# A change to a kernel

A Trainium2 kernel in Tile. Each change is traced through the code before it is run; then its result is given, and at the end why.

## The inputs

From the reference program:

~~~python
D_MODEL = 1024
BATCH = 1
SEQ = 1024
DEPTH = 1
CHUNK = 64
HEAD_DIM = 64
MIX_WIDTH = D_MODEL
A_HEADS = (MIX_WIDTH // 2) // HEAD_DIM
A_KV_HEADS = 2
A_GROUP = A_HEADS // A_KV_HEADS
A_WINDOW = 128
A_BAND_CHUNKS = -(-A_WINDOW // CHUNK) + 1
B_HEADS = (MIX_WIDTH - A_HEADS * HEAD_DIM) // HEAD_DIM
B_LEFT_CHUNKS = 8
B_BAND_CHUNKS = B_LEFT_CHUNKS + 1
B_MAX_REL = 128
D_FF = 4 * D_MODEL
EPS = 1e-6
NEG_INF = -1e30
QA_W = A_HEADS * HEAD_DIM
KA_W = A_KV_HEADS * HEAD_DIM
QB_W = B_HEADS * HEAD_DIM
PROJ_W = QA_W + 2 * KA_W + 3 * QB_W
kernel_name = "hybrid_swa_sink_chunk_relpos_block"
_drawn_inputs = setup_inputs
def setup_inputs(seed: int = 0) -> dict:
    key = jax.random.key(seed)
    ks = jax.random.split(key, 13)
    f32 = jnp.float32
    def nrm(k, shape, scale):
        return jax.random.normal(k, shape, f32) * scale
    return {
        "x": nrm(ks[0], (BATCH, SEQ, D_MODEL), 1.0),
        "norm1_g": 1.0 + nrm(ks[1], (DEPTH, D_MODEL), 0.02),
        "w_in": nrm(ks[2], (DEPTH, D_MODEL, PROJ_W), D_MODEL ** -0.5),
        "sinks_a": nrm(ks[3], (DEPTH, A_HEADS), 0.5),
        "rel_bias_b": nrm(ks[4], (DEPTH, B_HEADS, 2 * B_MAX_REL + 1), 0.1),
        "out_norm_a_g": 1.0 + nrm(ks[5], (DEPTH, QA_W), 0.02),
        "out_norm_b_g": 1.0 + nrm(ks[6], (DEPTH, QB_W), 0.02),
        "w_out": nrm(ks[7], (DEPTH, MIX_WIDTH, D_MODEL), MIX_WIDTH ** -0.5),
        "norm2_g": 1.0 + nrm(ks[8], (DEPTH, D_MODEL), 0.02),
        "w_ff1": nrm(ks[9], (DEPTH, D_MODEL, D_FF), D_MODEL ** -0.5),
        "w_ff2": nrm(ks[10], (DEPTH, D_FF, D_MODEL), D_FF ** -0.5),
        "final_norm_g": 1.0 + nrm(ks[11], (D_MODEL,), 0.02),
    }
def setup_inputs(seed=0):
    import zlib
    import numpy as np
    out = dict(_drawn_inputs(seed))
    spreads = {}
    factors = {'out_norm_a_g': 5.267, 'out_norm_b_g': 5.081, 'norm2_g': 3.961, 'final_norm_g': 2.823}
    for name, (base, spread) in spreads.items():
        noise = np.random.default_rng([zlib.crc32(name.encode()), seed]).standard_normal(out[name].shape)
        drawn = base * np.exp(spread * noise) if base else spread * noise
        out[name] = __import__('jax').numpy.asarray(drawn.astype(out[name].dtype))
    for name, factor in factors.items():
        out[name] = (out[name] * factor).astype(out[name].dtype)
    return out
~~~

## The kernel

This version passes the check below. Parts that the changes do not touch are left out, as marked.

~~~python
from contextlib import ExitStack
import concourse.bass as bass
import concourse.tile as tile
from concourse import mybir
from concourse._compat import with_exitstack
from concourse.masks import make_identity
F32 = mybir.dt.float32
F32R = mybir.dt.float32r
I32 = mybir.dt.int32
F16 = mybir.dt.float16
AF = mybir.ActivationFunctionType
ALU = mybir.AluOpType
PSUM = bass.MemoryType.PSUM
DRAM = bass.MemoryType.DRAM
P = 128
SEQ = 1024
D = 1024
NK = D // P
TB = SEQ // P
HALF = 512
DFF = 4096
NQ = DFF // (4 * P)
HD = 64
EPS = 1e-6
NEG = -1e30
# ... lines 26 to 29 left out
TST = 3
LOW_COLS = 256
GQ = 2
# ... lines 33 to 42 left out
ROWS_FROM = 0.3
POOL_NORM = ((1, 0), (1, 1))
EARLY = 7
P_UP = 14
# ... lines 47 to 54 stand in the diff
def kernel_body(
    ctx: ExitStack,
    tc: tile.TileContext,
    x: bass.AP,
# ... lines 59 to 68 left out
    w_out: bass.AP,
# ... lines 70 to 74 left out
):
    nc = tc.nc
    cp = ctx.enter_context(tc.tile_pool(name="cp", bufs=1))
    main = ctx.enter_context(tc.tile_pool(name="main", bufs=1))
    cv = ctx.enter_context(tc.tile_pool(name="cv", bufs=1))
    small = ctx.enter_context(tc.tile_pool(name="small", bufs=4))
# ... lines 81 to 83 left out
    def page(shape, name, dt=F32R):
        return main.tile(shape, dt, tag="pg", bufs=NPAGES, name=name)
    def stage(shape, name, dt=F32):
        return main.tile(shape, dt, tag="ws", bufs=3, name=name)
# ... lines 88 to 99 left out
    ogc = cv.tile([P, 8], F32, name="ogc")
# ... lines 101 to 104 left out
    def load(dst, src, mark=False):
        ins = nc.sync.dma_start(dst, src)
        if last_load[0] is not None:
            dep = mybir.DependencyInfo(mybir.DependencyClass.NoSync, mybir.DependencyReason.DATA)
            tc.add_manual_dep(ins.ins, last_load[0], dep, reason="program order")
        if mark:
            last_load[0] = ins.ins.name
    pe_order = {"on": False, "last": None}
    def pe(ins):
        if pe_order["on"]:
            if pe_order["last"] is not None:
# ... lines 116 to 118 left out
    class InOrder:
        def __init__(self, engine):
            self.engine, self.last = engine, None
        def __getattr__(self, op):
            def issue(*args, **kw):
                ins = getattr(self.engine, op)(*args, **kw)
                if self.last is not None:
# ... lines 126 to 130 left out
    def after(ins, mark=None, key=None):
        if mark:
            turned[mark] = ins.ins.name
        elif key in turned:
            dep = mybir.DependencyInfo(mybir.DependencyClass.NoSync, mybir.DependencyReason.DATA)
            tc.add_manual_dep(ins.ins, turned.pop(key), dep, reason="program order")
# ... lines 137 to 140 left out
    def split_l(engine, lo, full, hi):
        return engine.tensor_tensor(lo, full, f(hi), ALU.subtract)
    def rstd(ss, n, width, name, r=None, then=None, scale=None, eps=None):
        if r is None:
# ... lines 145 to 148 left out
        scale = 1.0 / (4 * n) if scale is None else scale
        nc.scalar.activation(u, ss, AF.Sqrt, bias=eps4 if eps is None else eps, scale=scale)
        if then is not None:
            nc.scalar.activation(warm, u[:, :1], then, scale=0.0)
        nc.vector.tensor_scalar(w, ss, scale, EPS / 4 if eps is None else eps, ALU.mult, ALU.add)
# ... lines 154 to 166 left out
    def in_turn(key, ins):
        if key is not None:
            if key in last_act:
                dep = mybir.DependencyInfo(mybir.DependencyClass.NoSync, mybir.DependencyReason.DATA)
                tc.add_manual_dep(ins.ins, last_act[key], dep, reason="program order")
            last_act[key] = ins.ins.name
    def load_weight(src, shape, name, low_engine, cuts=1, pieces=1):
        st = stage(shape, f"st_{name}")
        w = [page(shape, f"w{hl}_{name}") for hl in range(2)]
        key = "o" if name[0] == "o" else None
        def steps():
            n = shape[1] // cuts
            for i in range(0, shape[1], n):
                load(st[:, i : i + n], src[:, i : i + n])
                for j in range(i, i + n, n // pieces):
                    c = slice(j, j + n // pieces)
                    in_turn(key, nc.scalar.activation(w[0][:, c], st[:, c], AF.Copy))
                    width = shape[2] if len(shape) > 2 else 1
                    short = min(n // pieces, LOW_COLS // width) if low_engine is nc.gpsimd else n // pieces
                    for k in range(j, j + n // pieces, short):
                        c = slice(k, k + short)
                        split_l(low_engine, w[1][:, c], st[:, c], w[0][:, c])
                yield
        if cuts > 1:
            return w, steps()
        for _ in steps():
            pass
        return w
# ... lines 195 to 200 stand in the diff
    def bits_of(top, name, least=-90):
        nc.vector.tensor_scalar(top, top, 2.0**least, None, ALU.max)
        e = small.tile([P, 1], F32, tag="e", bufs=2, name=f"e_{name}")
        nc.vector.tensor_scalar(e.bitcast(I32), top.bitcast(I32), 0xFF << 23, None, ALU.bitwise_and)
# ... lines 205 to 208 left out
    def root_of_bits(e):
        i = e.bitcast(I32)
        nc.vector.tensor_scalar(i, i, float(1 << 23), 0.5, ALU.add, ALU.mult)
        nc.vector.tensor_scalar(i, i, 0xFF << 23, None, ALU.bitwise_and)
        nc.vector.tensor_scalar(i, i, 1.0, float(63 << 23), ALU.mult, ALU.add)
# ... lines 214 to 222 stand in the diff
        nc.vector.tensor_reduce(top, spread, mybir.AxisListType.X, ALU.max)
        return bits_of(top, name, least)
    ap_ = ExitStack()
    sp_ = ExitStack()
    sp = sp_.enter_context(tc.tile_pool(name="sp", bufs=1))
# ... lines 228 to 233 left out
    topA = cv.tile([P, 2], F32, name="topA")
# ... lines 235 to 237 left out
    gains = cv.tile([P, 8], F32, name="gains_o")
    owdn = cv.tile([P, 2], F32, name="owdn")
    g1c = cv.tile([P, 8], F32, name="g1c")
    R1 = page([P, SEQ], "R1", F32)
    nT = [[[page([P, 2, HALF], f"nT{t}{hl}{g}") for g in range(4)] for hl in range(2)] for t in range(2)]
    xs = {}
    def split_xT(t, k, src, gain, act=nc.scalar, dve=nc.vector):
        hi, lo = (nT[t][hl][k // 2][:, k % 2] for hl in range(2))
        act.activation(hi, src, AF.Copy, scale=gain)
        dve.scalar_tensor_tensor(lo, src, gain, f(hi), ALU.mult, ALU.subtract)
# ... lines 248 to 253 left out
    def load_start():
        ws = {kind: [page([P, NK, P], f"w{hl}_{name}") for hl in range(2)] for kind, _, name, _ in first_three}
        act, dve = InOrder(nc.scalar), InOrder(nc.vector)
        def split_w(kind, p, src, high, wait=False):
            hi, lo = (w[:, 2 * p : 2 * p + 2] for w in ws[kind])
            src = src.rearrange("p (a b) -> p a b", a=2)
            if high is dve:
                high.tensor_copy(hi, src)
            else:
                high.activation(hi, src, AF.Copy)
# ... lines 264 to 270 left out
        w0 = sp.tile([P, D], F32, tag="xr", bufs=4, name="w0")
# ... lines 272 to 291 left out
    def token_scales(t):
        ss = small.tile([P, 4], F32, tag="ss4", name=f"ss1_{t}")
        for b in range(4):
            tb = 4 * t + b
            xr = sp.tile([P, D], F32, tag="xr", bufs=4, name=f"xr{tb}")
            load(xr, x[tb * P : (tb + 1) * P, :], True)
            nc.scalar.activation(xr, xr, AF.Square, accum_out=ss[:, b : b + 1])
        rstd(ss, D, 4, f"n1_{t}", r1[:, 4 * t : 4 * t + 4], AF.Exp if t else None)
    def scales_along(t):
# ... lines 301 to 303 left out
        nc.scalar.activation(R1[:, t * HALF : (t + 1) * HALF], tp, AF.Copy)
# ... lines 305 to 308 left out
    def place(acc, kind, name, dst, t, low_engine, st=None, rest=None):
# ... lines 310 to 313 left out
        if st is not None:
            pass
        elif name == "vA":
            st = page([P, 2, HALF], f"ts_{name}_{t}")
        else:
            st = main.tile([P, 2, HALF], F32R, tag="tst", bufs=TST, name=f"ts_{name}_{t}")
        c = slice(t * HALF, (t + 1) * HALF)
        if kind == "v":
            nc.vector.tensor_tensor(f(st[:, 0]), acc, R1[:, c], ALU.mult)
            nc.vector.tensor_reduce(
                topA[:, t : t + 1], f(st[:, 0]), mybir.AxisListType.X, ALU.max, apply_absolute_value=True
            )
            return lambda *where: turn_v(st, name, dst, t, *where)
        if kind[0] == "q":
            nc.vector.scalar_tensor_tensor(f(st[:, 1]), acc, HD**-0.5, R1[:, c], ALU.mult, ALU.mult)
        else:
            nc.vector.tensor_tensor(f(st[:, 1]), acc, R1[:, c], ALU.mult)
        nc.scalar.activation(st[:, 0], f(st[:, 1]), AF.Copy)
        split_l(low_engine, st[:, 1], f(st[:, 1]), st[:, 0])
        def copies(heads):
            for hl in range(2):
                for s in heads:
                    src = f(st[s * HD : (s + 1) * HD, hl])
                    if kind == "q":
                        last = nc.sync.dma_start(f(dst[s][hl * HD : (hl + 1) * HD, c]), src)
                    else:
                        for rep in range(2):
                            last = nc.sync.dma_start(f(dst[2 * hl + s][rep * HD : (rep + 1) * HD, c]), src)
            return last.ins.name
        if rest is None:
            return copies(range(2))
        rest.append(lambda: copies((1,)))
        return copies((0,))
    def turn_v(st, name, dst, t, psum, tag, bufs):
        tp = psum.tile([P, 4, 2, HD], F32, tag=tag, bufs=bufs, name=f"vt_{name}_{t}")
        for b in range(4):
            transpose(tp[:, b].rearrange("p a c -> p (a c)"), f(st[:, 0, b * P : (b + 1) * P]), ident)
# ... lines 351 to 354 left out
    def keys_b(acc, kind, name, dst, t, low_engine):
# ... lines 356 to 365 left out
        split = name == "qB3"
# ... lines 367 to 379 left out
    def values_b(acc, name, dst, t):
# ... lines 381 to 385 left out
        st = halves[name]
# ... lines 387 to 389 left out
        st = st.rearrange("p a b -> p (a b)")
        top, e, up, down = (small.tile([P, 1], F32, tag=f"v{i}", bufs=2, name=f"{i}_{name}") for i in ("top", "e", "up", "down"))
        nc.vector.tensor_reduce(top, st, mybir.AxisListType.X, ALU.max, apply_absolute_value=True)
# ... lines 393 to 418 left out
    def in_proj(c0, kind, name, dst, new, w=None, ts=range(2)):
# ... lines 420 to 422 left out
        for t in ts:
            acc = aps.tile([P, HALF], F32, tag="w", bufs=2, name=f"ip_{name}_{t}")
            for k in range(NK):
                project(acc, w, t, (k,))
                if k == NK - 1:
                    if t == 0 and new is not None:
# ... lines 429 to 440 left out
    KA, VA, Q = new_k("A"), new_v("A"), new_q("A0")
# ... lines 442 to 447 left out
    fb = page([P, 3, 2 * P], "b_A0", F32)
    load(fb[:, 2], dist)
# ... lines 450 to 452 left out
    load(psink, sinks.partition_broadcast(P))
    load(ogc, og)
    def first_acc(n, t):
        return sps.tile([P, HALF], F32, tag=f"ip{n}{t}", bufs=1, name=f"ip_{first_three[n][2]}_{t}")
    def first_place(n, t, acc):
        kind, _, name, dst = first_three[n]
        st = None
        if kind != "v":
            st = page([P, 2, HALF], f"ts_{name}_{t}") if t else sp.tile([P, 2, HALF], F32R, tag="xs", bufs=7, name=f"ts_{name}_{t}")
        return place(acc, kind, name, dst, t, nc.vector, st, rest if kind == "k" else None)
# ... lines 463 to 476 left out
    rest.pop()()
# ... lines 478 to 489 left out
    rest.pop()()
# ... lines 491 to 493 left out
    aps = ap_.enter_context(tc.tile_pool(name="aps", bufs=1, space=PSUM, reuse_waits="tile"))
    group_ps = [ExitStack()]
    group_ps.append(group_ps[0].enter_context(tc.tile_pool(name="psA", bufs=1, space=PSUM, reuse_waits="tile")))
    def banks_of_b():
        if group_ps[0] is not ap_:
            group_ps[0].close()
            group_ps[:] = [ap_, ap_.enter_context(tc.tile_pool(name="psB", bufs=1, space=PSUM, reuse_waits="tile"))]
        return group_ps[1]
    at = ap_.enter_context(tc.tile_pool(name="at", bufs=1, reuse_waits="tile"))
# ... lines 503 to 505 left out
    def pool_of_b():
        if not only_b:
            only_a.close()
            only_b.append(ap_.enter_context(tc.tile_pool(name="atB", bufs=1, reuse_waits="tile")))
        return only_b[0]
    bias_b = [at.tile([P, 5 * P], F32, name=f"b_B{s}") for s in range(2)]
# ... lines 512 to 516 left out
        return pool.tile([P, k * P], F32, tag="P", bufs=3, name=name)
    def window(kind, i):
        nb = min(i, 1 if kind == "A" else 4) + 1
# ... lines 520 to 533 left out
    def exponentials(kind, i, bias, init, S, pr, nm, sm):
        k0, n = window(kind, i)
        w = (2 if kind == "A" else 5) * P
# ... lines 537 to 543 left out
        nc.scalar.activation(pr, pr, AF.Exp, bias=nm, scale=-1.0, accum_out=sm)
        return k0, n, pr
    def stats(name):
        return [small.tile([P, 4], F32, tag=t, name=f"{t}_{name}") for t in ("nm", "sm", "rc")]
    def split_transposed(tp, T, lo, hi):
        after(nc.scalar.activation(T[:, 0, lo:hi], tp, AF.Copy), None, "ACT")
# ... lines 550 to 556 stand in the diff
            self.m = j if kind == "A" else 4 + j
            self.bias, self.out = [], {}
        def biases(self):
            if self.kind == "A" and self.j == 0:
                return first_bias
            if self.bias:
                return self.bias
# ... lines 564 to 570 stand in the diff
                nc.sync.dma_start(b, dist)
                nc.gpsimd.tensor_scalar(b, b, 2.0 ** -(h + 1), None, ALU.mult)
                self.bias.append(b)
            return self.bias
# ... lines 575 to 583 stand in the diff
            return self.out[t]
        def finish(self, t):
            by_act = self.kind == "B" and self.m < 7
            if not by_act:
                self.squares(t, by_act)
            Y = self.out[t]
            if self.y is None:
                y = page([P, 2, HALF], f"y{t}_{self.m}", F16)
            else:
                if t == 0:
                    self.y.append(page([P, 2, 2, HALF], f"y_{self.m}", F16))
                y = self.y[0][:, t]
            nc.scalar.activation(y[:, 0], Y, AF.Copy)
# ... lines 597 to 603 stand in the diff
            Y = self.out[t]
            c = slice(t * HALF, (t + 1) * HALF)
            if self.j == 0 and t == 0:
                sq[self.kind] = page([P, SEQ], f"sq{self.kind}", F32)
            acc = sq[self.kind][:, c]
            down = self.V[1] if self.kind == "B" else None
            if self.j == 0 and by_act:
                nc.scalar.activation(acc, Y, AF.Square, scale=down)
            elif self.j == 0:
                nc.gpsimd.tensor_tensor(acc, Y, Y, ALU.mult)
            elif self.m == 7 and t == 1:
                y2 = page([P, HALF], f"y2{t}_{self.m}", F32)
                nc.scalar.activation(y2, Y, AF.Square, scale=down)
                nc.vector.tensor_tensor(acc, acc, y2, ALU.add)
            else:
                y2 = page([P, HALF], f"y2{t}_{self.m}", F32)
                if self.kind == "B":
                    nc.scalar.activation(y2, Y, AF.Square, scale=down)
# ... lines 622 to 624 left out
    class UnitA:
        def __init__(self, pair, i0):
            self.pair, self.i0, self.name = pair, i0, f"A{pair.j}_{i0}"
# ... lines 628 to 632 left out
        def score(self, s):
# ... lines 634 to 639 left out
            for b in range(2):
                scores("A", self.i0 + b, p.Q[s], p.K[j // 2 :: 2], S[:, b : b + 1])
            for b in range(2):
                c = slice(2 * s + b, 2 * s + b + 1)
                self.P[b, s] = exponentials(
                    "A", self.i0 + b, p.biases()[s], nsink[:, h : h + 1],
# ... lines 646 to 650 left out
            for s in range(2):
                c = slice(2 * s, 2 * s + 2)
# ... lines 653 to 658 left out
        def turn(self, u):
            if group_ps[0] is ap_:
                tp = aps.tile([P, HALF], F32, tag="w", bufs=2, name=f"pt_{self.name}_{u}")
# ... lines 662 to 672 left out
        def apply(self, u):
            p = self.pair
            if u == 0:
                self.av = aps.tile([P, 2, 2, P], F32, tag="av", bufs=2, name=f"av_{self.name}")
# ... lines 677 to 690 left out
            c = slice(self.i0 % 4 * P, (self.i0 % 4 + 2) * P)
            v = lambda a: a.rearrange("p (a b) -> p a b", a=2)
            for s in range(2):
                y = v(ym[s * HD : (s + 1) * HD, c])
                nc.scalar.activation(y, self.av[HD:, :, s, :], AF.Copy, scale=upA[HD:])
                nc.vector.scalar_tensor_tensor(y, self.av[:HD, :, s, :], upA[:HD], y, ALU.mult, ALU.add)
            if self.i0 % 4 == 2:
                p.finish(self.i0 // 4)
    defer, pairs_b, ends = [], [], []
    class UnitB:
# ... lines 701 to 707 left out
        def score(self, b):
            p, h = self.pair, self.h
            if b == 0:
                self.nm, self.sm, self.rc = stats(self.name)
                banks_of_b()
                pool, cols = (pool_of_b(), 40) if self.t else (at, 20)
                self.G = pool.tile([P, cols, P], F16, tag=f"T16_{self.t}", bufs=2, name=f"G_{self.name}")
            c = slice(b, b + 1)
            S = group_ps[1].tile([P, 2, 512], F32, tag="S", bufs=2, name=f"S_{self.name}_{b}")
            pt = at.tile([P, 5 * P], F32, tag="P", bufs=3, name=f"P_{self.name}_{b}")
            scores("B", self.i0 + b, p.Q[self.s], p.K[self.s :: 2], S)
            if defer:
                defer.pop(0)[1]()
# ... lines 721 to 740 stand in the diff
            self.at[self.i0 + b] = (at - k0, n // P)
            at = (at - PLACES[self.t][b - b % 2 if self.t or b > 1 else 1]) * P
            return H[:, at : at + n], H[:, at + n : at + 2 * n], q, self.rc[:, b : b + 1]
        def upper(self, b0, H):
            c = slice(b0, b0 + 2)
            nc.vector.tensor_scalar(self.sm[:, c], self.sm[:, c], 2.0**-P_UP, None, ALU.mult)
            nc.vector.reciprocal(self.rc[:, c], self.sm[:, c])
            for b in (b0, b0 + 1):
                hi, _, q, rc = self.pieces(b, H)
                nc.scalar.activation(hi, q, AF.Copy, scale=rc)
        def lower(self, b0, H):
            for b in (b0, b0 + 1):
                hi, lo, q, rc = self.pieces(b, H)
                nc.vector.scalar_tensor_tensor(lo, q, rc, hi, ALU.mult, ALU.subtract)
            o = PLACES[self.t][b0 if self.t or b0 else 1]
# ... lines 756 to 761 stand in the diff
        def apply(self, kb):
            p = self.pair
            first, last = kb == self.kbs[0], kb == self.kbs[-1]
            if first:
                while any(q[0] is self for q in defer):
                    defer.pop(0)[1]()
                self.av = aps.tile([P, HALF], F32, tag="av", bufs=2, name=f"av_{self.name}")
# ... lines 769 to 782 left out
            ends.append(self.end)
        def end(self):
            p = self.pair
            y = p.rows(self.t)[self.s * HD : (self.s + 1) * HD]
            nc.scalar.activation(y, self.av[HD:], AF.Copy, scale=2.0**-Y_DOWN)
            nc.vector.scalar_tensor_tensor(y, self.av[:HD], 2.0**-Y_DOWN, y, ALU.mult, ALU.add)
# ... lines 789 to 816 stand in the diff
            matmul(ps[:, tb : tb + 1], sq[kind][:, tb * P : (tb + 1) * P], ones, start=True, stop=True)
        if kind == "B":
            return rstd(ps, HALF, TB, f"g{kind}", r)
        v, r, q = (small.tile([P, TB], F32, tag=f"{t}gA", bufs=1, name=f"{t}gA") for t in "vrq")
# ... lines 821 to 825 left out
            nc.gpsimd.tensor_scalar(q, q, -0.5, 1.5, ALU.mult, ALU.add)
            nc.gpsimd.tensor_tensor(r, r, q, ALU.mult)
        nc.vector.tensor_scalar(r, r, dnA, owdn[:, :1], ALU.mult, ALU.mult)
        return r
# ... lines 830 to 846 stand in the diff
        y = ys[q][:, tb // 4, :, tb % 4 * P : (tb % 4 + 1) * P]
        mm3(ps, (y[:, 0], y[:, 1]), [v[:, c] for v in ws[q]], q == 0, q == 3)
    class Filler:
# ... lines 850 to 852 left out
        def add(self, name, work, started=False):
            self.queue.append([name, work, started])
        def ready(self, n):
            for item in self.queue[:n]:
                if not item[2] and (item[0] != "out" or item is self.queue[0]):
# ... lines 858 to 864 left out
        def step(self):
            while self.queue:
# ... lines 867 to 870 left out
                except StopIteration:
                    self.queue.pop(0)
        def steps(self, n):
            self.due += n
            while self.due >= 1:
                self.due -= 1
                self.step()
        def finish(self, name):
            while any(q[0] == name for q in self.queue):
                self.step()
    def interleave(unit, nexts, n_fill, fill_first):
        rows = len(unit.second)
        at_row = NEXT_AT.get((rows, len(nexts)), [n * rows // len(nexts) for n in range(len(nexts))])
        done = 0
        for r, work in enumerate(unit.second):
            work()
            if fill_first:
                fill.steps(n_fill / rows)
            while done < len(nexts) and at_row[done] <= r:
# ... lines 890 to 893 left out
    def interleave_b(unit, nexts, n_fill):
        rows = len(unit.second)
# ... lines 896 to 899 left out
        for k, (at, kind, n) in enumerate(sorted(events)):
            fill.steps(n_fill * (at - spent))
            spent = at
            (unit.second if kind else nexts)[n]()
            if ends and (k == 0 or unit is units[-1][0] and k == len(events) - 1):
                ends.pop()()
        fill.steps(n_fill * (1 - spent))
        while defer and not todo:
            defer.pop(0)[1]()
    def out_proj_a():
        ys, ws = [], []
        for m in range(4):
            ws.append(out_weight(m))
# ... lines 913 to 918 stand in the diff
            for n in range(8):
                q, dh = (n // 2, n % 2) if tb == 0 else (n % 4, n // 4)
                c = slice(dh * HALF, (dh + 1) * HALF)
                if q == 0:
                    ps[dh] = aps.tile([P, HALF], F32, tag="w", bufs=2, name=f"op_A_{tb}_{dh}")
                out_proj_step(ps[dh], ys, ws, q, tb, c)
# ... lines 925 to 927 left out
                if q == 3:
                    o = main.tile([P, HALF], F32, tag="tst", bufs=TST, name=f"o{tb}_{dh}")
                    nc.scalar.activation(o, ps[dh], AF.Copy, scale=rA[:, tb : tb + 1])
# ... lines 931 to 934 left out
    units, y67 = [], [[], []]
    fill.add("A1", ahead_A1, True)
    for j in range(4):
        if j > 1:
            fill.add(f"A{j}", in_proj(QA0 + j * P, "q", f"qA{j}", Qs[j], new_q))
        pair = Pair("A", j, Qs[j], KA, VA)
        units += [(UnitA(pair, i0), f"A{j}", A_FILL) for i0 in range(0, TB, 2)]
    for j in range(4):
# ... lines 943 to 951 left out
        pairs_b.append(pair)
        units += [(UnitB(pair, s, t), f"B{j}", B_FILL[4 * j + 2 * t + s]) for t in range(2) for s in range(2)]
    fill.add("out", out_proj_a())
    ahead = []
    def look_ahead(n):
        while len(ahead) < n and todo:
            unit, name, _ = todo.pop(0)
            fill.finish(name)
            ahead.append(unit)
            yield from unit.first
    todo = list(units)
    ys, ws = [], []
    for n, piece in enumerate(look_ahead(LOOK_AHEAD)):
        piece()
        fill.steps(START_FILL)
        if n == 1:
# ... lines 968 to 987 stand in the diff
            interleave(unit, nexts, n_fill, ahead and ahead[-1].name[0] == "B")
        else:
            interleave_b(unit, nexts, n_fill)
    fill.finish("out")
    rB = small.tile([P, TB], F32, tag="rB", bufs=1, name="rB")
    ys[2:] = [y67[0][0], y67[1][0]]
# ... lines 994 to 1004 left out
    def page16(shape, name, alloc=None):
        return (alloc or page)(shape, name, F16)
    class Top:
        def __init__(self, name, slot, n):
            self.name, self.slot, self.n, self.count = name, slot, n, 0
            self.cols = small.tile([P, 8], F32, tag="tops", bufs=4, name=f"tops_{name}")
        def column(self):
            self.count += 1
            return self.cols[:, self.count - 1 : self.count]
# ... lines 1014 to 1018 left out
        def gather(self):
            assert self.count == self.n
            self.top = small.tile([P, 1], F32, tag="top", bufs=3, name=f"top_{self.name}")
            nc.vector.tensor_reduce(self.top, self.cols[:, : self.n], mybir.AxisListType.X, ALU.max)
        def spread(self):
            self.all = mps.tile([P, P], F32, tag="tp", bufs=2, name=f"all_{self.name}")
            transpose(self.all, self.top.to_broadcast([P, P]), ident)
        def write(self):
            queue[0].dma_start(tops[self.slot].rearrange("a p -> p a"), self.top)
# ... lines 1028 to 1030 left out
        def bits(self, least=-90):
            top = small.tile([P, 1], F32, tag="topall", bufs=3, name=f"topall_{self.name}")
            nc.vector.tensor_reduce(top, self.all, mybir.AxisListType.X, ALU.max)
            return bits_of(top, self.name, least)
        def bits_of_root(self, least):
            return root_of_bits(self.bits(2 * least))
    def pair_psum(name):
        return mps.tile([P, 2, HALF], F32, tag="ab", bufs=3, name=name)
    g2b = mp.tile([P, D], F32, tag="gb", name="g2b")
    nc.sync.dma_start(g2b, norm2_g.partition_broadcast(P))
    xdown, xscale, xeps = (scale_tile(t, "", 1) for t in ("xdown", "xscale", "xeps"))
    def scale_of_x():
        top = small.tile([P, 1], F32, tag="top", bufs=3, name="top_x")
        nc.vector.tensor_reduce(top, g2b, mybir.AxisListType.X, ALU.max, apply_absolute_value=True)
        e = bits_of(top, "x", -40)
# ... lines 1046 to 1048 left out
        nc.vector.tensor_scalar(xscale, xscale, 1.0 / (4 * D), None, ALU.mult)
    opb = {}
    def out_proj_b(tb, qs):
        if 0 in qs:
            opb[tb] = pair_psum(f"op_B_{tb}")
        for q in qs:
            for dh in range(2):
                out_proj_step(opb[tb][:, dh], ys, ws, q, tb, slice(dh * HALF, (dh + 1) * HALF))
            turn()
    rows = {}
    def residual(tb):
        h = hres[tb]
        ps = flat(opb.pop(tb))
# ... lines 1062 to 1064 left out
        return rstd(ss, D, 1, f"n2_{tb}", scale=xscale, eps=xeps)
    def rows2(tb, r=None):
        if r is None:
            r = residual(tb)
        h = hres.pop(tb)
# ... lines 1070 to 1072 left out
        else:
            rows[tb] = page([P, 2, HALF], f"n2_{tb}", F32)
# ... lines 1075 to 1077 left out
    def turn():
        if turns:
            for work in turns.pop(0):
                work()
    def part(n):
        return slice(n * 2 * P, (n + 1) * 2 * P)
# ... lines 1084 to 1090 left out
    def operand(p, n, g, src, engine):
# ... lines 1092 to 1094 left out
        nc.scalar.activation(hi, src, AF.Copy)
        engine.tensor_tensor(lo, src, hi, ALU.subtract)
    def first_half(d, n, g):
# ... lines 1098 to 1100 left out
        nc.scalar.activation(full, turned(0, d, n, g), AF.Copy)
        operand(1 + d, n, g, full, pool)
    def second_half(n, g):
        if g not in S:
            F[2, g] = page([P, 2, HALF], f"F2{g}", F32)
            S[g] = [(page if g else page2)([P, 2, HALF], f"S{i}_{g}", F32) for i in range(4)]
        a11, _, a22 = (F[d, g][:, :, part(n)] for d in range(3))
        nc.scalar.activation(a22, turned(1, 1, n, g), AF.Copy)
# ... lines 1109 to 1111 left out
        dve.tensor_tensor(s3, a11, a21, ALU.subtract)
# ... lines 1113 to 1122 left out
        turns.append([lambda f=f, a=a: f(*a) for f, *a in works])
# ... lines 1124 to 1178 left out
    def split(full, name, engine, alloc, up=None):
        w = alloc(name)
        w = [w[:, hl] for hl in range(2)]
        if up is not None and engine is pool:
            nc.scalar.activation(full, full, AF.Copy, scale=up)
            up = None
        nc.scalar.activation(w[0], full, AF.Copy, scale=1.0 if up is None else up)
        if up is None:
            engine.tensor_tensor(w[1], full, w[0], ALU.subtract)
        else:
            engine.scalar_tensor_tensor(w[1], full, up, w[0], ALU.mult, ALU.subtract)
        return w
# ... lines 1191 to 1205 left out
    def product1(n, p):
# ... lines 1207 to 1216 left out
        for u in range(2):
            cols = slice(u * P, (u + 1) * P)
# ... lines 1219 to 1237 left out
        top = topf[n][:, {3: 0, 7: 1, 2: 2, 4: 3}[p] :][:, :1]
# ... lines 1239 to 1259 left out
        top, col = topf.pop(n), topu[n // GQ].column()
# ... lines 1261 to 1279 left out
    for tb, r in enumerate([residual(0), residual(1)]):
        rows2(tb, r)
    load1(0)
    for tb in range(2, TB):
        if tb in (3, 5):
# ... lines 1285 to 1295 left out
        if tb in (2, 3):
# ... lines 1297 to 1299 left out
        if tb in (4, 5):
            prepare1(0, tb - 3, tb - 4)
        if tb in (3, 4):
# ... lines 1303 to 1391 left out
    for at, (n, p) in enumerate(order1):
# ... lines 1393 to 1399 left out
        for work in chores.get((n, p), ()):
# ... lines 1401 to 1434 left out
    fps = ctx.enter_context(tc.tile_pool(name="fps", bufs=1, space=PSUM, reuse_waits="tile"))
# ... lines 1436 to 1438 left out
    banks, gains = {}, []
# ... lines 1440 to 1463 left out
    def final(tb, dve, act, first=None):
# ... lines 1465 to 1470 left out
        def square(dst, src, name, base):
            ss = small.tile([P, 1], F32, tag="ssf", bufs=6, name=f"ssf_{tb}_{name}")
            act.activation(dst, src, AF.Square, scale=down if scaled and name != "1" else 1.0, accum_out=ss)
            if name == "last":
                act.activation(u, ss, AF.Sqrt, bias=base, scale=1.0 / (4 * D))
# ... lines 1476 to 1479 left out
        def base_of(ss, to, base):
            dve.tensor_scalar(to, ss, 1.0 / (4 * D), EPS / 4 if base is None else base, ALU.mult, ALU.add)
            return to
        ss, to = square(tmp[:, cs[1]], h[1], "1", None)
# ... lines 1484 to 1489 left out
        else:
            for m in range(2):
                c = slice(m * 2 * P, (m + 1) * 2 * P)
# ... lines 1493 to 1507 left out
        if tb < 7:
            g = gains[0] if first is None else gfb
# ... lines 1510 to 1513 left out
        for j in range(2):
            if tb in (5, 6) and j:
                yield
            if j:
                act.activation(tmp[:, cs[1]], tmp[:, cs[1]], AF.Copy, scale=r)
# ... lines 1519 to 1522 left out
    for at, (g, p, n) in enumerate(order2[:-GQ]):
# ... lines 1524 to 1537 left out
        if at in (1, 3, 9):
# ... lines 1539 to 1544 left out
        if (g, p) == (NQ // GQ - 1, 3) and n % GQ == GQ - 1:
            gains.append(fps.tile([P, D], F32, tag=f"{'ab'[1 ^ g % 2]}0", bufs=1, name="gains"))
            nc.scalar.activation(gains[0], gfb, AF.Copy)
        if (g, p) == (NQ // GQ - 1, 7):
# ... lines 1549 to 1552 left out
            for _ in range(4):
                for work in two:
                    next(work)
# ... lines 1556 to 1559 left out
    for work in finals:
        next(work)
    ends, rest = [], h
    def end_bank(tag):
        m = len(ends)
        ends.append(fps.tile([P, 2 * P], F32, tag=tag, bufs=1, name=f"end{m}"))
        in_order[1].activation(ends[m], rest[:, 2 * m * P : 2 * (m + 1) * P], AF.Copy, scale=up)
    end_bank(f"{'ab'[1 ^ g % 2]}1")
    def last_product(ps, q, cols):
        for n in range(n0, n0 + GQ):
            (uh, ul), (wh, wl) = ops2[n, p]
            c = slice(q * P, (q + 1) * P)
            for i in range(2):
                mm3(ps, (uh[:, i, c], ul[:, i, c]), (wh[:, i, cols], wl[:, i, cols]), False, n > n0 and i == 1, True)
# ... lines 1574 to 1579 left out
    last_product(banks["a"][0][:, 0], 0, slice(0, HALF))
# ... lines 1581 to 1583 left out
    last_product(banks["a"][1][:, 0], 2, slice(0, HALF))
# ... lines 1585 to 1588 left out
    last_product(onto, 1, slice(0, HALF))
    steps(2, 2, 1, 2)
    last_product(ends[0], 3, slice(0, 2 * P))
    steps(3, 1, 3, 1)
    last_product(ends[1], 3, slice(2 * P, HALF))
    steps(3, 3, 1, 3, 3, 3)
_INS = [
    "x", "xT", "first", "first_w", "second", "start", "w_in", "sinks_a", "relb", "dist", "og", "w_out", "norm2_g", "w_ff1", "w_ff2", "final_norm_g",
]
def _lay_out(inputs):
    import numpy as np
    a = {n: np.ascontiguousarray(v) for n, v in inputs.items()}
    rel = a["rel_bias_b"][0]
# ... lines 1602 to 1607 stand in the diff
    og = np.concatenate([a["out_norm_a_g"][0], a["out_norm_b_g"][0]]).reshape(8, 128).T
    xT = a["x"][0].T.reshape(8, 128, 2, 512).transpose(2, 0, 1, 3)
    w_in = a["w_in"][0].reshape(8, 128, -1, 128).transpose(2, 1, 0, 3)
    cols = {"k": w_in[KA0 // P], "q": w_in[QA0 // P], "v": w_in[VA0 // P]}
    def two(kind, p):
        return cols[kind][:, 2 * p : 2 * p + 2].reshape(128, 256)
# ... lines 1614 to 1619 left out
    lay = {
        "x": a["x"][0], "xT": xT[1], "first": first, "first_w": first_w, "second": xT[0, 1], "start": start, "w_in": w_in, "sinks_a": a["sinks_a"][0],
        "relb": band, "dist": d, "og": og, "w_out": a["w_out"][0], "norm2_g": a["norm2_g"][0],
# ... lines 1623 to 1625 left out
def build(arrays):
    import concourse.bacc as _bacc
    nc = _bacc.Bacc("TRN2", target_bir_lowering=False, num_devices=1, dynamic_dma_scratch_size=512)
    args = [nc.dram_tensor(f"in_{n}_dram", arrays[n].shape, F32, kind="ExternalInput").ap() for n in _INS]
    args.append(nc.dram_tensor("out_0_dram", (SEQ, D), F32, kind="ExternalOutput").ap())
# ... lines 1631 to 1633 left out
def kernel(**inputs):
# ... lines 1635 to 1638 left out
    return r.results[0]["out_0_dram"].reshape(1, SEQ, D)
~~~

## The check

Each version is built for the chip and then run in the instruction-level simulator with its race detector on. The run must end, and the outputs must be finite and agree with the reference within bounds. A version can fail by a data race, a semaphore race, a deadlock, NaN or inf, wrong values, a read of memory that it has not written, or a refusal by the build. The simulator fills memory that was never written with NaN and refuses most reads of bytes that still belong to an earlier tile. Tile gives a tile its slot at its first write; tiles of one tag take their slots in the order in which the code first writes them, while other ready work may be reordered; a deadlock over slots is found when the kernel is built. The race detector takes semaphore waits and drains, with what follows from them, as order. Queue order serves between TensorE's matmuls and transposes, except in the row-tile case below; on another engine it does not order a compute instruction's write after an earlier compute instruction's read, whatever the distance. It also counts as data races, when nothing orders them, two engines on one PSUM bank and 32-partition quadrant, reads included; two matmuls from different row tiles of one tiling mode into one bank and quadrant; and two Pool instructions in which different Q7 cores both read or both write the same 16 partitions, the cores being counted from each operand's start partition. A wait on an engine's compute instruction covers its earlier compute instructions. Most reads of SBUF or PSUM bytes last written under another tensor's name are refused, padding included.

## Change 1, to the kernel above

~~~diff
--- before.py
+++ after.py
@@ -47,8 +47,8 @@
 PLACES = ((4, 0, 6, 12), (0, 10, 20, 30))
 V_UP = 13
 Y_UP, Y_DOWN, O_UP = 13, 14, 12
-BOUND_AT = 2
-SPREAD_B = "B7_0"
+BOUND_A, PIECES_A, BOUND_B = 3, 9, 13
+SPREAD_A, SPREAD_B = (9, 10), ("B7_0", "B6_1")
 PAD = 40
 X_UP, W_UP, U_UP = 7, 12, 11
 @with_exitstack
@@ -195,6 +195,7 @@
     def dram(shape, name, dt=F32):
         return dp.tile(shape, dt, tag=name, name=name)
     yd = dram([6, P, 2, 2, HALF], "yd", F16)
+    wod = dram([4, P, 2, D], "wod", F16)
     hB = [dram([P, 2, D], f"hB{n}") for n in range(TB // 2)]
     tops = [dram([1, P], f"top{n}") for n in range(NQ + NQ)]
     ud = [[dram([P, 2, HALF], f"ud{n}_{p}") for p in range(1, 8)] for n in range(NQ)]
@@ -214,9 +215,11 @@
         return e
     def scale_tile(tag, name, bufs):
         return small.tile([P, 1], F32, tag=tag, bufs=bufs, name=f"{tag}_{name}")
-    def bits_over(cols, name, psum, tag, bufs, least):
+    def top_over(cols, name):
         top = scale_tile("gtop", name, 2)
         nc.vector.tensor_reduce(top, cols, mybir.AxisListType.X, ALU.max)
+        return top
+    def bits_over(top, name, psum, tag, bufs, least):
         spread = psum.tile([P, P], F32, tag=tag, bufs=bufs, name=f"all_{name}")
         transpose(spread, top.to_broadcast([P, P]), ident)
         top = scale_tile("gall", name, 2)
@@ -550,7 +553,12 @@
         low = split_l(nc.vector, T[:, 1, lo:hi], tp, T[:, 0, lo:hi])
         after(low, None, "DVE")
         turned["low"] = low.ins.name
-    sq = {}
+    sq, late = {}, []
+    def issue_late(units):
+        while late and late[0][0] >= units:
+            late.pop(0)[1]()
+        for work in late:
+            work[0] += 1
     class Pair:
         def __init__(self, kind, j, Q, K, V, y=None):
             self.kind, self.j, self.Q, self.K, self.V, self.y = kind, j, Q, K, V, y
@@ -564,7 +572,6 @@
             for s in range(2):
                 if self.kind == "B":
                     self.load_bias(s)
-                    self.mask_bias(s)
                     continue
                 h = 2 * self.j + s
                 b = atA.tile([P, 2 * P], F32, tag="bias", bufs=2, name=f"b_A{h}")
@@ -575,9 +582,6 @@
         def load_bias(self, s):
             nc.sync.dma_start(bias_b[s], relb[2 * self.j + s])
             self.bias.append(bias_b[s])
-        def mask_bias(self, s):
-            nc.gpsimd.memset(bias_b[s][:HD, 5 * P - HD :], NEG)
-            nc.gpsimd.memset(bias_b[s][HD:, :HD], NEG)
         def rows(self, t):
             if t not in self.out:
                 self.out[t] = at.tile([P, HALF], F32, tag="Y", bufs=2, name=f"Y{self.m}_{t}")
@@ -597,7 +601,7 @@
             low = nc.vector if (self.m, t) == (7, 1) else nc.gpsimd
             low.tensor_tensor(y[:, 1], Y, y[:, 0], ALU.subtract)
             if self.y is None:
-                nc.sync.dma_start(yd[self.m, :, t], y)
+                late.append([0, lambda: nc.sync.dma_start(yd[self.m, :, t], y)])
             if by_act:
                 self.squares(t, by_act)
         def squares(self, t, by_act):
@@ -721,20 +725,17 @@
             self.P[b] = exponentials("B", self.i0 + b, p.biases()[self.s], BIG, S, pt, self.nm[:, c], self.sm[:, c])
             if defer:
                 defer.pop(0)[1]()
-            if b % 2:
-                self.next_bias(b == 1)
+            if b == 1:
+                self.next_bias()
             if b % 2:
                 H = at.tile([P, 20 * P], F16, tag="P16", bufs=3, name=f"H_{self.name}_{b}")
                 defer.append((self, lambda: self.upper(b - 1, H)))
                 defer.append((self, lambda: self.lower(b - 1, H)))
-        def next_bias(self, load):
+        def next_bias(self):
             s, j = 1 - self.s, self.pair.j + self.s
             if self.s != self.t or j in (0, 4):
                 return
-            if load:
-                pairs_b[j].load_bias(s)
-            else:
-                pairs_b[j].mask_bias(s)
+            pairs_b[j].load_bias(s)
         def pieces(self, b, H):
             k0, n, q = self.P[b]
             at = PLACES[self.t][b]
@@ -756,6 +757,8 @@
             w = 20 if self.t else (14 if b0 else 6)
             nc.sync.dma_start_transpose(self.G[:, o : o + w], H[:, : w * P])
         def step(self, n):
+            if n == 2:
+                issue_late(0)
             self.apply(self.kbs[n])
         def span(self, kb):
             return range(max(kb, self.i0), min(kb + 4, self.i0 + 3) + 1)
@@ -789,28 +792,63 @@
             if self.s:
                 p.finish(self.t)
     def scale_of_y():
-        e = bits_over(topA, "yA", aps, "w", 2, -50)
+        e = bits_over(top_over(topA, "yA"), "yA", aps, "w", 2, -50)
         power(upA, e, -1.0, 254 + Y_UP)
         power(dnA, e, 1.0, -Y_UP)
         nc.vector.tensor_scalar(dnA2, dnA, dnA, 1.0 / HALF, ALU.mult, ALU.mult)
         nc.vector.tensor_tensor(og2, ogc, ogc, ALU.mult)
-    def scale_of_weights(group):
+    def factors(group):
         c = slice(4 * group, 4 * group + 4)
+        return c, (gains if group else ogc)[:, c]
+    def top_of_weights(group):
+        c, g = factors(group)
         t = small.tile([P, 4], F32, tag="wbound", bufs=2, name=f"wbound{group}")
-        g = ogc[:, c]
         if group:
-            g = gains[:, c]
             nc.vector.tensor_tensor(og2[:, c], g, g, ALU.mult)
         nc.vector.tensor_tensor(t, wsq[:, c], og2[:, c], ALU.mult)
-        e = root_of_bits(bits_over(t, f"o{group}", aps, "w", 2, -80))
+        return top_over(t, f"o{group}")
+    def scale_of_weights(group, top):
+        c, g = factors(group)
+        e = root_of_bits(bits_over(top, f"o{group}", aps, "w", 2, -80))
         up = scale_tile("oup", str(group), 2)
         power(up, e, -1.0, 254 + O_UP)
         power(owdn[:, group : group + 1], e, 1.0, -O_UP)
         nc.vector.tensor_scalar(gains[:, c], g, up, None, ALU.mult)
+    def load_wout(m, name):
+        st = stage([P, D], f"{name}{m}")
+        load(st, w_out[m * P : (m + 1) * P, :])
+        return st
     def bound_weights(m):
-        st = stage([P, D], f"bo{m}")
-        load(st, w_out[m * P : (m + 1) * P, :])
+        st = load_wout(m, "bo")
         return lambda: nc.scalar.activation(st, st, AF.Square, accum_out=wsq[:, m : m + 1])
+    def split_weights(m, st):
+        w = page([P, 2, D], f"w_o{m}", F16)
+        g = gains[:, m : m + 1]
+        for j in range(2):
+            c = slice(j * HALF, (j + 1) * HALF)
+            in_turn("o", nc.scalar.activation(w[:, 0, c], st[:, c], AF.Copy, scale=g))
+            nc.vector.scalar_tensor_tensor(w[:, 1, c], st[:, c], g, w[:, 0, c], ALU.mult, ALU.subtract)
+        return w
+    def pieces_of_weights(m):
+        st = load_wout(m, "so")
+        def split():
+            w = split_weights(m, st)
+            later.append(lambda: nc.sync.dma_start(wod[m], w))
+        return split
+    later, ahead2 = [], []
+    def weights_chores(n):
+        if later:
+            later.pop(0)()
+        if ahead2 and ahead2[0][0] <= n:
+            ahead2.pop(0)[1]()
+        for at, m0, work in ((BOUND_A, 0, bound_weights), (PIECES_A, 0, pieces_of_weights), (BOUND_B, 4, bound_weights)):
+            if 0 <= n - at < 4:
+                ahead2.append((n + 2, work(m0 + n - at)))
+        if n == SPREAD_A[0]:
+            tops_o[0] = top_of_weights(0)
+        if n == SPREAD_A[1]:
+            scale_of_weights(0, tops_o[0])
+    tops_o = {}
     def group_rstd(kind, psum, tag, bufs, r):
         ps = psum.tile([P, TB], F32, tag=tag, bufs=bufs, name=f"ss_{kind}")
         for tb in range(TB):
@@ -830,17 +868,16 @@
     nc.vector.tensor_scalar(nsink, psink, -1.0, None, ALU.mult)
     def load_y(m):
         y = page([P, 2, 2, HALF], f"y_{m}", F16)
-        nc.sync.dma_start(y, yd[m])
+        nc.sync.dma_start(y[:, 0], yd[m, :, 0])
         return y
+    def load_rest(m, y):
+        nc.sync.dma_start(y[:, 1], yd[m, :, 1])
     def out_weight(m):
-        st = stage([P, D], f"st_o{m}")
-        w = page([P, 2, D], f"w_o{m}", F16)
-        load(st, w_out[m * P : (m + 1) * P, :])
-        g = gains[:, m : m + 1]
-        for j in range(2):
-            c = slice(j * HALF, (j + 1) * HALF)
-            in_turn("o", nc.scalar.activation(w[:, 0, c], st[:, c], AF.Copy, scale=g))
-            nc.vector.scalar_tensor_tensor(w[:, 1, c], st[:, c], g, w[:, 0, c], ALU.mult, ALU.subtract)
+        if m < 4:
+            w = page([P, 2, D], f"w_r{m}", F16)
+            nc.sync.dma_start(w, wod[m])
+        else:
+            w = split_weights(m, load_wout(m, "st_o"))
         return w[:, 0], w[:, 1]
     hres = {}
     def out_proj_step(ps, ys, ws, q, tb, c):
@@ -913,6 +950,9 @@
             ys.append(load_y(m))
         yield
         for tb in range(TB):
+            if tb == 1:
+                for m in range(4):
+                    load_rest(m, ys[m])
             h = hres[tb] = page([P, D], f"h{tb}", F32)
             nc.sync.dma_start(h, x[tb * P : (tb + 1) * P, :])
             ps = {}
@@ -968,20 +1008,22 @@
             turn_last(aps, "w", 2)
         if n == 2:
             scale_of_y()
-    bound = None
     for n, (unit, name, n_fill) in enumerate(units):
-        if bound is not None:
-            bound()
-        bound = bound_weights(n - BOUND_AT) if 0 <= n - BOUND_AT < 8 else None
+        if unit.name[0] == "A" or n == 16:
+            issue_late(1)
+        weights_chores(n)
         if unit.name == "B2_0":
-            scale_of_weights(0)
             rA = group_rstd("A", aps, "w", 2, None)
-        if unit.name == SPREAD_B:
-            scale_of_weights(1)
+        if unit.name == SPREAD_B[0]:
+            tops_o[1] = top_of_weights(1)
+        if unit.name == SPREAD_B[1]:
+            scale_of_weights(1, tops_o[1])
         ahead.remove(unit)
         if unit is units[-1][0]:
             for m in range(4, 8):
                 ys.append(load_y(m) if m < 6 else y67[m - 6])
+                if m < 6:
+                    load_rest(m, ys[-1])
                 ws.append(out_weight(m))
         nexts = list(look_ahead(LOOK_AHEAD))
         if unit.name[0] == "A":
@@ -1602,6 +1644,8 @@
     far = np.repeat(rel[:, 256:], 512, axis=1)
     ext = np.concatenate([far, rel[:, 255:0:-1]], axis=1)
     band = np.stack([ext[:, 127 - p : 127 - p + 640] for p in range(128)], axis=1)
+    band[:, :64, 576:] = NEG
+    band[:, 64:, :64] = NEG
     d = -np.abs(128 + np.arange(128)[:, None] - np.arange(256)[None, :]).astype(np.float32)
     d[:64, 192:] = NEG
     d[64:, :64] = NEG
~~~

### Trace

1. The hunks in order.
 - Constants: `BOUND_A, PIECES_A, BOUND_B = 3, 9, 13`, `SPREAD_A = (9, 10)`, and `SPREAD_B` becomes a pair of unit names.
 - DRAM tile `wod` [4, P, 2, D] F16.
 - `bits_over` is cut into `top_over` (tag `gtop`, 2 slots) and the transpose half.
 - `late` and `issue_late` are new.
 - `mask_bias` and its two Pool memsets are removed; `_lay_out` writes NEG into `band`.
 - `finish` queues the `yd` store instead of issuing it.
 - `UnitB.step` calls `issue_late(0)` at n == 2.
 - `scale_of_weights` is split; `load_wout`, `split_weights`, `pieces_of_weights` and `weights_chores` are new (tags `ws` with 3 slots, `pg`, PSUM `w` with 2).
 - `load_y` reads half 0 and `load_rest` half 1; `out_weight` reads `wod` for m < 4.
 - The out projection calls `load_rest` at tb == 1, and the unit loop is rewired.

2. Mask. The old memsets covered `bias_b[s][:HD, 5 * P - HD :]`, which is rows 0-63, columns 576-639, and `[HD:, :HD]`, rows 64-127, columns 0-63. `band` stacks 128 slices of [8, 640] on axis 1, so it is [8, 128, 640]. `band[:, :64, 576:]` and `band[:, 64:, :64]` are the same cells, with the same NEG. `np.stack` gives a fresh writable array. The bytes of `bias_b` now have one writer, the `load_bias` DMA, and the memset's ordering edge has nothing left to guard. `next_bias()` still runs at b == 1, where the load was already placed. Equal values.

3. Does a queued store capture the wrong `y` or `t`? The lambda sits in `finish`, and each call has its own `y`, `t` and `self`. Entries are lists, so `work[0] += 1` is legal. No loop variable is shared.

4. Is every `yd` part stored before it is read? There are 16 A units (n = 0..15) and 16 B units (n = 16..31). Pair 0, t = 0 finishes in unit 1: `issue_late(1)` at n = 2 raises its count to 1 and at n = 3 issues it. Pair 3, t = 0 finishes at n = 13 and is issued at n = 15. Pair 3, t = 1 finishes at n = 15; n = 16 raises its count, and `issue_late(0)` in unit 16's `step(2)` issues it. The shortest B window has four key blocks (t = 0, queries 0..3), so n == 2 exists in every B unit. The old `scale_of_weights(0)` sat at B2_0, n = 20 (order B0_0, B1_0, B0_1, B1_1, B2_0), and the old `out_weight` read those gains; in the passing code "out" therefore opened no earlier than 20, and the filler counts are unchanged. Both `load_y` and the tb == 1 `load_rest` then follow all A stores.

5. B parts of `yd`. Only m = 4 and 5 have `self.y is None`, as `yd` has six entries and m = 6, 7 come from `y67`. Pair m = 5 ends with B3_1, n = 23; its `end` is popped in unit 24 at k == 0, and a later `step(2)` issues the store. The loads are at the last unit, n = 31. Seven units lie between.

6. Half loads. `y[:, 0]` and `yd[m, :, 0]` are both [P, 2, HALF]. `out_proj_step` reads `y[:, tb // 4]`: half 0 for tb 0..3, half 1 from tb 4. `load_rest` is issued at tb == 1 for A and straight after `load_y` for B, so half 1 is written before its first reader in code, and Tile adds the wait.

7. Chores by hand.
 - n = 3..6 load `bo0..3`; entries (5..8) are popped one per call at n = 5..8, writing `wsq[:, 0..3]`.
 - n = 9 runs `top_of_weights(0)` after the last of these. `og2` comes from `scale_of_y`, before the unit loop.
 - n = 10 runs `scale_of_weights(0)`, writing `gains[:, 0:4]`.
 - n = 9..12 load `so0..3`; splits run at n = 11..14, after the gains exist.
 - `later` is popped at n = 12..15, so `wod[3]` is stored at n = 15, before the reader from n = 20.
 - n = 13..16 load `bo4..7`, popped at 15..18.
 At n = 13 and 14 the queue holds so2/so3 entries first; their due numbers 13 and 14 match. Nothing stalls or is skipped.

8. Group 1. `top_of_weights(1)` at B7_0 (n = 29) reads `wsq[:, 4:8]`, complete at 18, and `gains[:, 4:8]`, whose initial writer is in left-out lines but was already read at the same unit. Scaling moves to B6_1 (n = 30); `split_weights(4..7)` runs at n = 31. Group 0 keeps `ogc` through `factors`. The rebinding `banks, gains = {}, []` comes long after every call of these closures.

9. `wod` shapes: `wod[m]` is [P, 2, D] F16 against `w` [P, 2, D] F16, 4096 bytes per partition, equal to the existing y page. No cast, so the sync queue may carry it. A store and the later load of its bytes on one queue are not ordered by it; the Trainium skill's DMA page asks for a completion wait, and the tracked DRAM tile gives Tile that store-to-load dependence.

10. PSUM. The `w`-tagged spread of group 0 now falls at n = 10, among the A units. An open `acc` can hold one of two slots; the spread takes the other and frees after its reduce. Its data comes only from `wsq`, `og2` and `ident`, none waiting for a later `w` tile. No circle over PSUM slots from this.

11. Stage slots. Can `ws` with 3 slots lock? Calls pop before loading, so at most two chore stages are held when a third is written, and a filler stage may fall between two calls. `bo` stages need no page and free themselves. `so` stages free after `split_weights`, which needs a `pg` slot. Suppose two filler stages were open beside so0 and so1: the second would wait for whichever of the three held slots comes free first, and so0's page comes later in code than that filler's own pages. That would be a circle only if none of the three could free before the second filler's own pages are written. `in_proj`'s weight opening and `fill.ready` are left out, so this combination can be neither shown nor excluded.

12. Page slots. A `w_o` page lives from the split to the `wod` store, and y pages live slightly longer. Both closing DMAs depend on no later page, so Tile may issue them when ready. A phase already passes transient `y` and `y2` pages through the tag, but `NPAGES` is not printed.

13. In-place and engine rules: the fp16 activations and `scalar_tensor_tensor` are the old instructions moved; `in_turn("o", ...)` adds an edge only from an earlier activation. Two `gtop` slots serve three tops, each read soon after.

14. Weighing: the values are unchanged, and each moved store precedes its read. The riskiest new access is the read of `wod[m]` in `out_weight`, closed by `later.append(lambda: nc.sync.dma_start(wod[m], w))` popped by n = 15. What remains is a slot circle over `ws` and `pg` at n = 9..14, which the printed lines do not establish. A pass is expected, with deadlock as the main alternative.

Verdict before the run: it passes the check (chance of passing: 79 in 100).

### Result

The version passed the check. It also gave the right result on a Trainium2 chip.

## Why change 1 passed

A near version read memory that it had not written, or went out of bounds:

~~~text
RuntimeError: Attempt to read data for sbuf tensor gains_o_187 (id: 22) accessed memory that's uninitialized
~~~

From that version to this one:

~~~diff
--- before.py
+++ after.py
@@ -48,5 +48,5 @@
 V_UP = 13
 Y_UP, Y_DOWN, O_UP = 13, 14, 12
-BOUND_A, PIECES_A, BOUND_B = 3, 8, 12
+BOUND_A, PIECES_A, BOUND_B = 3, 9, 13
 SPREAD_A, SPREAD_B = (9, 10), ("B7_0", "B6_1")
 PAD = 40
~~~

The easiest place to break is the first read of `gains[:, 0:4]` in `split_weights`. `weights_chores(n)` pops a due entry from `ahead2` first and calls `scale_of_weights(0, tops_o[0])` only afterwards, at n == `SPREAD_A[1]` = 10. The printed writer of those four columns is that function's `nc.vector.tensor_scalar(gains[:, c], g, up, None, ALU.mult)`.

An entry loaded at n is due at n + 2. With `PIECES_A` = 9, the first split is popped at n = 11, one call after the scale, so each split's read follows the write in code and Tile adds the wait.

In the near version `PIECES_A` = 8. The first split was due at n = 10 and ran at the top of the same call, before the scale below it. The message names `gains_o_187` as uninitialized; the likely reader is `in_turn("o", nc.scalar.activation(..., scale=g))` with m = 0.

The deciding rule comes from the code's order and the message: Tile can order a read after a write that was already issued in code, not after a later one. Moving `BOUND_B` from 12 to 13 keeps one chore load per call; alone it does not touch this read.

The trace in hindsight. The forecast was right. Step 7 decided it: scale at n = 10, splits at n = 11..14, "after the gains exist". It did not remark that the margin is one call, or that the pop stands above the scale within a call. Step 14 named the `wod[m]` read as riskiest; the near version broke on `gains` instead.

False in step 5: "Seven units lie between". The store is issued in unit 24 and the loads stand at n = 31, which leaves six units, 25 to 30.

The pass settles the doubts of steps 11 and 12 for this build: no slot circle over `ws` or `pg`. Steps 11 and 12 rested on left-out lines, as did step 8's initial writer of `gains[:, 4:8]`. Step 4's opening of "out" at n = 20 or later was inferred from the old code.

To carry over. When work is spread over loop trips by start constants and a delay, compute the trip of each first read and its writer, and where they share a trip, check their order inside the call.
